# A change to a kernel

A Trainium2 kernel in raw Bass for eight cores. Each change is traced through the code before it is run; then its result is given, and at the end why.

## The inputs

From the reference program:

~~~python
D_MODEL = 1024
BATCH = 8
SEQ = 2048
DEPTH = 2
DEC_BATCH = 8
DEC_SEQ = 64
PAST_LEN = 2048
CHUNK = 64
EPS = 1e-6
N_BRANCH = 3
POOL_WINDOWS = (2, 4, 8, 16)
POOL_GROUPS = 4
POOL_GW = D_MODEL // 8
D_A = POOL_GROUPS * POOL_GW
POOL_HIST = 16 - 1
SGU_LEN = 128
SGU_GROUPS = 4
D_B = D_MODEL // 2
SGU_GW = D_B // SGU_GROUPS
GLA_HEADS = 4
GLA_DK = D_MODEL // 2 // GLA_HEADS
GLA_DV = D_MODEL // GLA_HEADS
D_CK = GLA_HEADS * GLA_DK
D_CV = GLA_HEADS * GLA_DV
GLA_RANK = 16
GLA_NORMALIZER = 16.0
GLA_BLOCK = CHUNK // 4
SPLIT_SIZES = (D_A, D_A, D_B, D_B, D_B, D_CK, D_CK, D_CV, D_CV, GLA_RANK, N_BRANCH * D_MODEL)
D_IN = 2 * D_A + 3 * D_B + 2 * D_CK + 2 * D_CV + GLA_RANK + N_BRANCH * D_MODEL
def setup_inputs(seed: int = 0) -> dict:
    key = jax.random.key(seed)
    ks = jax.random.split(key, 26)
    nrm = lambda k, shape, s: jax.random.normal(k, shape, jnp.float32) * s
    D = D_MODEL
    return {
        "x_prompt": nrm(ks[0], (BATCH, SEQ, D), 1.0),
        "x_sample": nrm(ks[1], (DEC_BATCH, DEC_SEQ, D), 1.0),
        "state_pool": nrm(ks[2], (DEPTH, DEC_BATCH, POOL_HIST, D_A), 1.0),
        "state_gla": nrm(ks[3], (DEPTH, DEC_BATCH, GLA_HEADS, GLA_DK, GLA_DV), 1.0),
        "c_prompt": nrm(ks[4], (BATCH, D), 1.0),
        "c_sample": nrm(ks[5], (DEC_BATCH, D), 1.0),
        "ada_w": nrm(ks[6], (DEPTH, D, 3 * D), 0.3 * D ** -0.5),
        "ada_b": nrm(ks[7], (DEPTH, 3 * D), 0.1),
        "pre_norm_g": 1.0 + nrm(ks[8], (DEPTH, D), 0.05),
        "post_norm_g": 1.0 + nrm(ks[9], (DEPTH, D), 0.05),
        "w_in": nrm(ks[10], (DEPTH, D, D_IN), D ** -0.5),
        "pool_w": nrm(ks[11], (DEPTH, POOL_GROUPS, POOL_GW, POOL_GW), POOL_GW ** -0.5),
        "pool_scale": 1.0 + nrm(ks[12], (DEPTH, D_A), 0.1),
        "sgu_norm_g": 1.0 + nrm(ks[13], (DEPTH, D_B), 0.05),
        "sgu_w": nrm(ks[14], (DEPTH, SGU_GROUPS, SGU_LEN, SGU_LEN), SGU_LEN ** -0.5),
        "sgu_b": 1.0 + nrm(ks[15], (DEPTH, SGU_GROUPS, SGU_LEN), 0.1),
        "gla_wa2": nrm(ks[16], (DEPTH, GLA_RANK, D_CK), GLA_RANK ** -0.5),
        "gla_ba": nrm(ks[17], (DEPTH, D_CK), 0.1),
        "gla_norm_g": 1.0 + nrm(ks[18], (DEPTH, GLA_DV), 0.05),
        "w_oa": nrm(ks[19], (DEPTH, D_A, D), D_A ** -0.5),
        "w_ob": nrm(ks[20], (DEPTH, D_B, D), D_B ** -0.5),
        "w_oc": nrm(ks[21], (DEPTH, D_CV, D), D_CV ** -0.5),
        "w_out": nrm(ks[22], (DEPTH, D, D), D ** -0.5),
    }
~~~

## The kernel

This version passes the check below. Parts that the changes do not touch are left out, as marked.

~~~python
import numpy as np
from contextlib import ExitStack
import concourse.bass as bass
import concourse.mybir as mybir
from concourse.bass_utils import run_bass_kernel_spmd
F32 = mybir.dt.float32
BF16 = mybir.dt.bfloat16
AF = mybir.ActivationFunctionType
ALU = mybir.AluOpType
D = 1024
TP = 2048
TS = 64
NT = TP + TS
DEPTH = 2
# ... lines 15 to 21 left out
NTILE = 17
TILES = [(t * 128, 128) for t in range(16)] + [(TP, TS)]
BLOCKS = [(0, 512, (0, 1, 2, 3)), (512, 512, (4, 5, 6, 7)), (1024, 512, (8, 9, 10, 11)),
          (1536, 512, (12, 13, 14, 15)), (TP, TS, (16,))]
HT_O = 0
YC_O = HT_O + 8 * NT * 2
MT_O = YC_O + 16 * NT * 2
CO_O = MT_O + 8 * NT * 2
WA_O = CO_O + 14336
SC_O = WA_O + 51200
EX_O = SC_O + 10240
ARENA_B = EX_O + 8192
def esize(dt):
    return 4 if dt == F32 else 2
class Region:
    def __init__(self, arena, start, end):
        self.arena, self.p, self.end = arena, start, end
    def __call__(self, shape, dt):
        n = 1
        for s in shape[1:]:
            n *= s
        nbytes = (n * esize(dt) + 31) // 32 * 32
        assert self.p + nbytes <= self.end, (self.p, nbytes, self.end)
        v = self.arena[:, self.p // 4:(self.p + nbytes) // 4]
        if dt != F32:
            v = v.bitcast(dt)
        v = v[:, 0:n]
        if len(shape) == 3:
            v = v.rearrange("p (a b) -> p a b", b=shape[2])
        elif len(shape) == 4:
            v = v.rearrange("p (a b c) -> p a b c", b=shape[2], c=shape[3])
        self.p += nbytes
        return v[0:shape[0]] if shape[0] < 128 else v
K8 = 8192
def weight_plan():
# ... lines 57 to 87 stand in the diff
    w(1, "u", 4 * K8, K8, ("M.full.p", 0, 7, 4, 2))
    w(1, "gb", 0 * K8, K8, ("O.full", 0, 16, 1))
# ... lines 90 to 100 left out
def emit_program(table):
# ... lines 102 to 106 left out
    xin = din("xin", [NT, D])
# ... lines 108 to 110 left out
    ada_w = din("ada_w", [DEPTH, D, 3 * D])
    ada_b = din("ada_b", [DEPTH, 3 * D])
    pre_g = din("pre_g", [DEPTH, D])
    post_g = din("post_g", [DEPTH, D])
# ... lines 115 to 136 left out
    with ExitStack() as es:
        arena = es.enter_context(nc.sbuf_tensor("arena", [128, ARENA_B // 4], F32))
        banks = [es.enter_context(nc.psum_tensor(f"bank{i}", [128, 512], F32)) for i in range(8)]
# ... lines 140 to 145 left out
        def ev(name, *key):
            s = sem(name)
            count[name] += 1
            table[key] = (name, count[name])
            return s, 1
        def evd(name, *key):
            s = sem(name)
            count[name] += 16
            table[key] = (name, count[name])
            return s, 16
        def at(*key):
            name, n = table.get(key, ("first_pass", 0))
            return sem(name), n
        def pbf(b):
            return banks[b][:, :].bitcast(BF16)
        def resident(o, k):
            return Region(arena, o, ARENA_B)([128, k, NT], BF16)
        hT, ycat, mT = resident(HT_O, 8), resident(YC_O, 16), resident(MT_O, 8)
        rc = Region(arena, CO_O, WA_O)
        ident_f = rc([128, 128], F32)
        ident_b = rc([128, 128], BF16)
        masku = rc([128, 128], F32)
# ... lines 168 to 173 stand in the diff
        sgug_bc = rc([128, 512], F32)
        glag_bc = rc([128, 256], F32)
# ... lines 176 to 178 left out
        e16 = rc([128, 1], F32)
        modcs = [rc([128, 24, 2], F32) for _ in range(2)]
# ... lines 181 to 200 stand in the diff
        tA = [r([128, 512], F32) for _ in range(2)]
# ... lines 202 to 221 left out
        vb = [r([128, 1024], BF16) for _ in range(2)]
# ... lines 223 to 230 left out
        Sb = r([128, 4, 256], BF16)
# ... lines 232 to 238 stand in the diff
        gsg = [r([128, 512], F32) for _ in range(3)]
# ... lines 240 to 246 left out
        xnb1 = [r([128, 1024], BF16) for _ in range(2)]
        tmod1 = r([128, 8, 128], F32)
        junk1 = r([128, 1024], BF16)
        r = Region(arena, SC_O, EX_O)
# ... lines 251 to 264 stand in the diff
                W[l, name] = f[:, 0:4096].rearrange("p (k n) -> p k n", n=256)
# ... lines 266 to 272 left out
        def fill(pe, of, key, until):
            b = ring[of][turn[of] % len(ring[of])]
            turn[of] += 1
            if b in emptied:
                pe.wait_ge(*at(*emptied[b]))
            emptied[b] = until
            bank_of[key] = b
            return b
        def bank(*key):
            return bank_of[key]
        def mm8(pe, out, lhs, rhs, n=8):
            for k in range(n):
                ins = pe.matmul(out, lhsT=lhs(k), rhs=rhs(k), start=(k == 0), stop=(k == n - 1))
            return ins
        def steps(n, order):
            for step in range(n + max(order)):
                for s in order:
# ... lines 290 to 296 stand in the diff
            bi, h = divmod(u, 4)
            return (bi, h) + BLOCKS[bi]
# ... lines 299 to 305 stand in the diff
            pe.wait_ge(*at("k.ident"))
            pe.wait_ge(*at("crow.silu"))
            b = fill(pe, "main", ("crow",), ("scT",))
            for k in range(8):
# ... lines 310 to 339 stand in the diff
            pe.wait_ge(*at("P0.xn", l, t))
            b = fill(pe, "main", ("tp", l, t), ("P0.md1", l, t))
            pv = pbf(b).rearrange("p (k t) -> p k t", t=128)
            for k in range(8):
                ins = pe.transpose(out=pv[:, k, 0:R], in_=xn[0:R, k * 128:(k + 1) * 128], identity=ident_b[0:R, 0:R])
            ins.then_inc(*ev("pe_P0", "P0.full", l, t))
        def pe_A(pe, l):
            wa, wg = W[l, "a"], W[l, "ga"]
            for _, s, it in steps(20, (2, 0)):
# ... lines 349 to 353 left out
                if s == 0:
# ... lines 355 to 368 left out
                    if it == 0:
                        pe.wait_ge(*at("w", l, "ga"))
# ... lines 371 to 376 stand in the diff
            bi, g = AORD[it // 4], it % 4
            c0, Wd, tl = BLOCKS[bi]
# ... lines 379 to 391 left out
        def pe_B(pe, l):
            wv, wu, wg = W[l, "vb"], W[l, "u"], W[l, "gb"]
            pe.wait_ge(*at("w", l, "vb"))
            for t in range(NTILE):
                c0, R = TILES[t]
                b = fill(pe, "main", ("B.v", l, t), ("B.vn", l, t) if t < 16 else ("B.vs", l))
                mm8(pe, banks[b][0:R, :], lambda k: hT[:, k, c0:c0 + R], lambda k: wv[:, k, :]).then_inc(
# ... lines 399 to 404 stand in the diff
            for it in range(20):
                bi, g = divmod(it, 4)
                c0, Wd, tl = BLOCKS[bi]
# ... lines 408 to 431 left out
        def pe_C(pe, l):
# ... lines 433 to 437 left out
            for s in range(-6, NTILE + 1):
# ... lines 439 to 501 left out
                if 0 <= s - 1 < NTILE:
# ... lines 503 to 506 left out
                    for c in range(8):
                        ins = pe.transpose(out=o[:, c, 0:R], in_=ycb[(s - 1) % 2][0:R, c * 128:(c + 1) * 128],
                                           identity=ident_b[0:R, 0:R])
                    ins.then_inc(*ev("pe_C", "C.full.y", l, s - 1))
            turn["main"] = turn["six"] % 6
            for it in range(20):
# ... lines 513 to 519 stand in the diff
            for dm in range(8):
                dp, dd = divmod(dm, 2)
# ... lines 522 to 525 left out
                for bi, (c0, Wd, tl) in enumerate(BLOCKS):
# ... lines 527 to 530 left out
                    if dm == 0:
                        pe.wait_ge(*at("G.y", l, 1, 4 * bi + 3))
                    for i in range(3):
                        b = fill(pe, "main", ("M.p", l, dm, bi, i), ("M.mul", l, dm, bi, i))
# ... lines 535 to 540 stand in the diff
            for _, s, t in steps(NTILE, OSTG if l == 0 else OSTG[5:]):
# ... lines 542 to 554 left out
                elif s == 2:
                    pe.wait_ge(*at("M.out", l, 7, min(t // 4, 4)))
                    for hf in range(2):
                        b = fill(pe, "main", ("O", l, t, hf), ("O.t", l, t, hf))
                        mm8(pe, banks[b][0:R, :], lambda k: mT[:, k, c0:c0 + R],
# ... lines 560 to 570 stand in the diff
                pe_C(pe, l)
                pe_M(pe, l)
                pe_O(pe, l)
# ... lines 574 to 587 stand in the diff
                           accum_out=P0[l][3][t % 4][0:R, 0:1]).then_inc(*ev("act_P0", "P0.sq", l, t))
        def act_nrm(act, l, t):
            c0, R = TILES[t]
            xa = xt[t % 8] if l == 0 else xo[t % NXO]
            sa = P0[l][3][t % 4]
            act.wait_ge(*at("P0.ms", l, t))
            act.activation(out=sa[0:R, 2:3], in_=sa[0:R, 1:2], func=AF.Ln, bias=epsc[0:R, :]).then_inc(
                *ev("act_P0", "P0.ln", l, t))
            act.wait_ge(*at("P0.ln", l, t))
            act.activation(out=sa[0:R, 2:3], in_=sa[0:R, 2:3], func=AF.Exp, scale=-0.5).then_inc(
                *ev("act_P0", "P0.rstd", l, t))
            act.wait_ge(*at("P0.rstd", l, t))
            if t >= 2:
                act.wait_ge(*at("P0.full", l, t - 2))
# ... lines 602 to 610 stand in the diff
                    continue
                bi, g = AORD[it // 4], it % 4
                c0, Wd, tl = BLOCKS[bi]
                if s == 0:
# ... lines 615 to 620 left out
                    act.activation(out=ab[:, 16:16 + Wd], in_=banks[bank("A.a", l, it)][:, 0:Wd],
                                   func=AF.Copy).then_inc(*ev("act_A", "A.copied", l, it))
                    act.wait_ge(*at("A.full.g", l, it))
                    if it >= 4:
# ... lines 625 to 630 stand in the diff
                        act.wait_ge(*at("A.pool", l, 4))
                    act.activation(out=orow[0:15, :], in_=banks[bank("A.o", l, bi)][0:15, :], func=AF.Copy).then_inc(
# ... lines 633 to 760 left out
        def act_O(act, l):
            act.wait_ge(*at("M.out", l, 7, 4))
            for _, s, t in steps(NTILE, OSTG if l == 0 else OSTG[5:]):
# ... lines 764 to 785 left out
                elif s == 2:
                    if t >= 5:
                        act.wait_ge(*at("O.t", l, t - 5, 1))
                    for hf in range(2):
# ... lines 790 to 792 left out
                        elif t > 0:
                            act.wait_ge(*at("O.sq", l, t - 1, 1))
                        act.activation(out=junko[0:R, :], in_=banks[bank("O", l, t, hf)][0:R, :], func=AF.Square,
# ... lines 796 to 806 stand in the diff
                act_C(act, l)
                act_M(act, l)
                act_O(act, l)
        def dve_setup(dve):
            dve.memset(ones_f, 1.0).then_inc(*ev("dve_setup", "ones"))
            dve.memset(epsc, EPS).then_inc(*ev("dve_setup", "ones"))
            dve.memset(onec, 1.0).then_inc(*ev("dve_setup", "ones"))
# ... lines 814 to 847 stand in the diff
            dve.wait_ge(*at("P0.sq", l, t))
            dve.tensor_scalar(out=sa[0:R, 1:2], in0=sa[0:R, 0:1], scalar1=1.0 / D, scalar2=None, op0=ALU.mult,
                              op1=ALU.bypass).then_inc(*ev("dve_P0", "P0.ms", l, t))
        def dve_md(dve, l, t):
            c0, R = TILES[t]
            sq = 0 if t < 16 else 1
            modc, tmod = modcs[l], P0[l][1]
            pv = pbf(bank("tp", l, t)).rearrange("p (k t) -> p k t", t=128)
            if t == 0:
                dve.wait_ge(*at("modc", l, 0))
            dve.wait_ge(*at("P0.full", l, t))
            if t >= 1:
                dve.wait_ge(*at("P0.hT", l, t - 1))
            dve.tensor_tensor(out=tmod[:, :, 0:R], in0=pv[:, :, 0:R],
                              in1=modc[:, 8:16, sq:sq + 1].broadcast_to([128, 8, R]), op=ALU.mult).then_inc(
                *ev("dve_P0", "P0.md1", l, t))
            dve.wait_ge(*at("P0.md1", l, t))
            dve.tensor_tensor(out=hT[:, :, c0:c0 + R], in0=tmod[:, :, 0:R],
                              in1=modc[:, 0:8, sq:sq + 1].broadcast_to([128, 8, R]), op=ALU.add).then_inc(
# ... lines 867 to 874 stand in the diff
                dve.wait_ge(*at("P0.full", 1, 16))
# ... lines 876 to 881 left out
            for _, s, it in steps(20, (2, 0)):
                if s is None:
                    continue
# ... lines 885 to 890 stand in the diff
                            dve.wait_ge(*at("A.full.h", l))
# ... lines 892 to 918 left out
                    if bi == 0:
                        dve.tensor_tensor(out=fx[:, 0:15], in0=src[:, 0:15], in1=invc[:, g * 16:g * 16 + 15],
                                          op=ALU.mult).then_inc(*ev("dve_A", "A.fx", l, it))
                        dve.wait_ge(*at("A.fx", l, it))
# ... lines 923 to 928 stand in the diff
                                             scalar=pscale[:, g:g + 1], in1=sga[it % 4][:, 0:Wd], op0=ALU.mult,
                                             op1=ALU.mult).then_inc(*ev("dve_A", "A.y", l, it))
        def dve_B(dve, l):
            dve.wait_ge(*at("small", l))
            for step, s, t in steps(NTILE, (1, 0)):
# ... lines 934 to 938 left out
                if s == 0:
# ... lines 940 to 942 left out
                    dve.bn_stats(out=st[0:R, 0:6], in_=pv[0:R, :]).then_inc(*ev("dve_B", "B.bn", l, t))
# ... lines 944 to 949 stand in the diff
                    if t == 16:
# ... lines 951 to 985 left out
            dve.tensor_tensor(out=yv, in0=yv, in1=banks[bank("G", l, hf, it)][:, 0:Wd], op=ALU.mult).then_inc(
                *ev("dve_G", "G.y", l, hf, it))
        def dve_C(dve, l):
# ... lines 989 to 1062 left out
                            *ev("dve_C", "C.yc", l, t, h))
            for it in range(20):
# ... lines 1065 to 1076 stand in the diff
                    for i in range(3):
# ... lines 1078 to 1085 left out
                        if i == 1:
                            dve.wait_ge(*at("M.mul", l, dm, bi, 1))
                            dve.tensor_tensor(out=tM[0][:, 0:Wd], in0=tM[0][:, 0:Wd], in1=tM[1][:, 0:Wd],
                                              op=ALU.add).then_inc(*ev("dve_M", "M.acc", l, dm, bi))
                    dve.wait_ge(*at("M.mul", l, dm, bi, 2))
# ... lines 1091 to 1096 stand in the diff
                if s is None:
# ... lines 1098 to 1102 left out
                elif s == 7:
                    dve_ms(dve, 1, t)
# ... lines 1105 to 1110 stand in the diff
                                *ev("dve_O", "O.idg", l, t))
                        dve.wait_ge(*at("O.G", l, t, 1))
# ... lines 1113 to 1120 left out
                elif s == 3:
# ... lines 1122 to 1125 left out
                    dve.tensor_scalar(out=sa[0:R, 3:4], in0=sa[0:R, 2:3], scalar1=1.0 / D, scalar2=None, op0=ALU.mult,
# ... lines 1127 to 1139 stand in the diff
                dve_C(dve, l)
# ... lines 1141 to 1177 left out
        def pool_C(pool, l):
            pool.wait_ge(*at("B.sgu", l))
            for s in range(-4, NTILE):
# ... lines 1181 to 1189 left out
                if 0 <= t < 15:
                    pool.wait_ge(*at("C.el", l, 4 * (t // 4) + 3))
                    for h in range(4):
                        pool.wait_ge(*at("C.T", l, t, h))
                        pool.tensor_scalar(out=Sb[:, h, :], in0=Tf[:, h, :], scalar1=elast[:, t, h:h + 1], scalar2=None,
                                           op0=ALU.mult).then_inc(*ev("pool_C", "C.S", l, t))
                if t == 15:
                    pool.wait_ge(*at("C.S0", l))
                    pool.tensor_copy(out=Sb2, in_=T2).then_inc(*ev("pool_C", "C.S", l, 15))
        def pool_A(pool, l):
            for it in range(20):
                bi, g = AORD[it // 4], it % 4
                if bi < 3:
                    pool.wait_ge(*at("A.d", l, it))
                    pool.tensor_copy(out=carry[:, g:g + 1], in_=tA[it % 2][:, 511:512]).then_inc(
                        *ev("pool_A", "A.carry", l, bi, g))
                    pool.tensor_copy(out=abuf[g][:, 0:16], in_=abuf[g][:, 512:528]).then_inc(
                        *ev("pool_A", "A.tail", l, bi, g))
        def pool_program(pool):
# ... lines 1209 to 1215 left out
            def load_to(l, name):
                while True:
                    e = WP[todo[0]]
                    load_weight(pool, e)
# ... lines 1220 to 1226 stand in the diff
                pool_A(pool, l)
                load_to(l, "k")
                load_to(l, ("gc", 1))
                pool_C(pool, l)
                if l + 1 < DEPTH:
# ... lines 1232 to 1243 left out
        def sp_small(sp, l):
# ... lines 1245 to 1260 left out
            sp.dma_start(out=glag_bc, in_=gla_g[l].partition_broadcast(128)).then_inc(*evd("small", "small", l))
            if l == 0:
# ... lines 1263 to 1285 stand in the diff
                for bi in (4, 3):
# ... lines 1287 to 1294 left out
                sp.dma_start(out=o_gla[l, 0].rearrange("h d v -> d h v"), in_=Tf).then_inc(*evd("o_gla", "C.gla", l, 15))
                sp.wait_ge(*at("C.fin", l, 16))
# ... lines 1297 to 1303 stand in the diff
                for t in range(NTILE + lag):
# ... lines 1305 to 1345 left out
    table = {}
# ... lines 1347 to 1398 left out
~~~

## The check

Each version is built for the chip and then run in the instruction-level simulator with its race detector on. The run must end, and the outputs must be finite and agree with the reference within bounds. A version can fail by a data race, a semaphore race, a deadlock, NaN or inf, wrong values, a read of memory that it has not written, or a refusal by the build. The simulator fills memory that was never written with NaN and refuses most reads of bytes that still belong to an earlier tile.

## Change 1, to the kernel above

~~~diff
--- before.py
+++ after.py
@@ -57,31 +57,31 @@
     plan = []
     def w(l, name, off, size, *after):
         plan.append((l, name, off, size, after))
-    for c in range(6):
-        w(0, ("ada", c), c * K8, K8)
-    w(0, "a", 0 * K8, K8, ("ada.full", 0, 0))
-    w(0, "ga", 1 * K8, K8, ("ada.full", 0, 1))
-    w(0, "vb", 2 * K8, K8, ("ada.full", 0, 2))
-    w(0, "u", 3 * K8, K8, ("ada.full", 0, 3))
-    w(0, "gb", 4 * K8, K8, ("ada.full", 0, 4))
+    w(0, "a", 0 * K8, K8, ("adaw", 4))
+    w(0, "ga", 1 * K8, K8)
+    w(0, "vb", 2 * K8, K8, ("x", 0, 11))
+    w(0, "u", 3 * K8, K8, ("x", 0, 15))
+    w(0, "gb", 4 * K8, K8)
     w(0, "zl", 6 * K8, 2048, ("zeros",))
-    w(0, "q", 5 * K8, K8, ("ada.full", 0, 5))
+    w(0, "q", 5 * K8, K8)
     w(0, "k", 0 * K8, K8, ("A.full.a", 0, 19))
     w(0, "vc", 1 * K8, 2 * K8, ("A.full.g", 0, 19), ("B.full.v", 0, 16))
     w(0, ("gc", 0), 3 * K8, K8, ("B.full.u", 0, 19))
     w(0, ("gc", 1), 4 * K8, K8, ("B.full.g", 0, 19))
-    w(1, ("ada", 0), 5 * K8, K8, ("C.full.q", 0, 19))
-    w(1, ("ada", 1), 0 * K8, K8, ("C.full.k", 0, 19))
-    w(1, ("ada", 2), 1 * K8, K8, ("C.full.v", 0, 16, 1))
-    w(1, ("ada", 3), 2 * K8, K8, ("C.full.v", 0, 16, 1))
-    w(1, ("ada", 4), 5 * K8, K8, ("ada.full", 1, 0))
-    w(1, ("ada", 5), 0 * K8, K8, ("ada.full", 1, 1))
-    w(0, ("m", 0), 0, 20480, ("ada.full", 1, 5), ("ada.full", 1, 2), ("ada.full", 1, 3))
-    w(0, ("m", 1), 20480, 20480, ("ada.full", 1, 3), ("G.full", 0, 0, 19), ("G.full", 0, 1, 19))
+    w(0, ("m", 0), 0, 20480, ("C.full.k", 0, 19), ("C.full.v", 0, 16, 1))
+    w(0, ("m", 1), 20480, 20480, ("C.full.v", 0, 16, 1), ("G.full", 0, 0, 19), ("G.full", 0, 1, 19))
+    w(0, ("ada", 4), -1, K8, ("C.full.y", 0, 16), ("C.sq", 0, 16, 3))
+    w(0, ("ada", 5), -1, K8, ("adac.full", 0))
     w(0, ("m", 2), 0, 20480, ("M.full.p", 0, 1, 4, 2))
-    w(1, "a", 5 * K8, K8, ("ada.full", 1, 4))
+    w(1, ("ada", 0), -1, K8, ("adac.full", 1))
+    w(1, ("ada", 1), -1, K8, ("adac.full", 2))
+    w(1, "a", 5 * K8, K8, ("C.full.q", 0, 19))
     w(0, ("m", 3), 20480, 20480, ("M.full.p", 0, 3, 4, 2))
+    w(1, ("ada", 2), -1, K8, ("adac.full", 3))
+    w(1, ("ada", 3), -1, K8, ("adac.full", 4))
     w(0, "wout", 0, 2 * K8, ("M.full.p", 0, 5, 4, 2))
+    w(1, ("ada", 4), -1, K8, ("adac.full", 5))
+    w(1, ("ada", 5), -1, K8, ("adac.full", 6))
     w(1, "zl", 6 * K8, 2048, ("C.full.z", 0, 4))
     w(1, "ga", 2 * K8, K8, ("M.full.p", 0, 7, 4, 2))
     w(1, "vb", 3 * K8, K8, ("M.full.p", 0, 7, 4, 2))
@@ -168,6 +168,9 @@
         invc = rc([128, 64], F32)
         ones_f = rc([128, 128], F32)
         scT = rc([128, 8, 2], BF16)
+        scTf = rc([128, 8, 2], F32)
+        adcs = [rc([128, 40], F32) for _ in range(2)]
+        smask = rc([128, 512], BF16)
         pool_wb = rc([128, 4, 128], BF16)
         WT = rc([128, 4, 128], BF16)
         pscale = rc([128, 4], F32)
@@ -181,20 +184,18 @@
         epsc = rc([128, 1], F32)
         onec = rc([128, 1], F32)
         crow = Region(arena, SC_O, EX_O)([2, 1024], F32)
-        stgs, mods, preg2s, postg2s = [], [], [], []
-        for l in range(DEPTH):
-            r = Region(arena, YC_O if l == 0 else MT_O, CO_O)
-            mods.append(r([2, 3072], F32))
-            preg2s.append(r([2, 1024], F32))
-            postg2s.append(r([2, 1024], F32))
-            r = Region(arena, SC_O + 4096, EX_O) if l == 0 else Region(arena, MT_O + 24576, CO_O)
-            stgs.append(r([128, 4, 128], F32))
-        r = Region(arena, YC_O + 24576, CO_O)
+        stgs = [Region(arena, SC_O + 4096, EX_O)([128, 4, 128], F32), Region(arena, MT_O + 24576, CO_O)([128, 4, 128], F32)]
+        r = Region(arena, YC_O, MT_O)
+        modr = r([2, 2048], F32)
+        adr = [r([40, 128], F32) for _ in range(2)]
+        r = Region(arena, YC_O + 4 * NT * 2, MT_O)
         xt = [r([128, 1024], F32) for _ in range(8)]
-        xnb0 = [r([128, 1024], BF16) for _ in range(2)]
-        tmod0 = r([128, 8, 128], F32)
+        xnb0 = [r([128, 1024], BF16) for _ in range(4)]
         junk0 = r([128, 1024], BF16)
-        st00 = [r([128, 4], F32) for _ in range(4)]
+        ssx = r([128, 17], F32)
+        rsx = r([128, 17], F32)
+        r = Region(arena, MT_O, CO_O)
+        adach = [r([128, 2048], F32) for _ in range(4)]
         r = Region(arena, MT_O, CO_O)
         abuf = [r([128, 528], F32) for _ in range(4)]
         abS = [r([128, 80], F32) for _ in range(4)]
@@ -232,7 +233,6 @@
         ktok = [r([128, 512], BF16) for _ in range(2)]
         attm = [r([128, 4, 128], BF16) for _ in range(2)]
         r = Region(arena, EX_O, ARENA_B)
-        smask = r([128, 512], BF16)
         ycb = [r([128, 1024], BF16) for _ in range(2)]
         junkc = [r([128, 256], BF16) for _ in range(2)]
         r = Region(arena, SC_O, EX_O)
@@ -251,14 +251,15 @@
         stO = [r([128, 8], F32) for _ in range(5)]
         junko = r([128, 512], BF16)
         st01 = [r([128, 4], F32) for _ in range(4)]
-        P0 = [(xnb0, tmod0, junk0, st00), (xnb1, tmod1, junk1, st01)]
+        P0 = [None, (xnb1, tmod1, junk1, st01)]
         WP = weight_plan()
         def wflat(off, size):
             o = WA_O + off
             return arena[:, o // 4:(o + size) // 4].bitcast(BF16)
+        ada_slot = Region(arena, EX_O, ARENA_B)([128, 4096], BF16)
         W, WG = {}, {}
         for l, name, off, size, _ in WP:
-            f = wflat(off, size)
+            f = wflat(off, size) if off >= 0 else ada_slot
             if name == "zl":
                 W[l, name] = f.rearrange("p (k n) -> p k n", n=128)
             elif isinstance(name, tuple) and name[0] == "m":
@@ -290,7 +291,9 @@
                     if 0 <= step - s < n:
                         yield step, s, step - s
                 yield step, None, None
-        P0_L0 = (6, 5, 4, 3, 2, 0)
+        XSEQ = (0, 1, 2, 3, 4, 5, 6, 7, 8, 9, 10, 11, 16, 12, 13, 14, 15)
+        XLATE = (8, 9, 10, 11, 16, 12, 13, 14, 15)
+        ADAC = ((0, 4), (0, 5), (1, 0), (1, 1), (1, 2), (1, 3), (1, 4), (1, 5))
         OSTG = (10, 9, 8, 7, 6, 5, 4, 3, 2, 0)
         NU = 20
         def unit(u):
@@ -299,7 +302,7 @@
         def of_tile(buf, t):
             bi, j = divmod(t, 4)
             return buf[bi % 2][:, :, j * 128:j * 128 + TILES[t][1]]
-        AORD = (0, 4, 1, 2, 3)
+        AORD = (0, 1, 2, 4, 3)
         def hist(l, t):
             return 0 if t < 16 else 1
         def pe_setup(pe):
@@ -310,30 +313,62 @@
                 ins = pe.transpose(out=banks[b][:, 2 * k:2 * k + 2], in_=crow[0:2, k * 128:(k + 1) * 128],
                                    identity=ident_f[0:2, 0:2])
             ins.then_inc(*ev("pe_setup", "crow.full"))
+            pe.wait_ge(*at("adr"))
+            b = fill(pe, "main", ("adr",), ("adc",))
+            for l in range(DEPTH):
+                ins = pe.transpose(out=banks[b][:, l * 64:l * 64 + 40], in_=adr[l], identity=ident_f[0:40, 0:40])
+            ins.then_inc(*ev("pe_setup", "adr.full"))
         def pe_small(pe, l):
             pe.wait_ge(*at("stg", l))
             b = fill(pe, "main", ("WT", l), ("WT", l))
             for g in range(4):
                 ins = pe.transpose(out=banks[b][:, g * 128:(g + 1) * 128], in_=stgs[l][:, g, :], identity=ident_f)
             ins.then_inc(*ev("pe_setup", "WT.full", l))
-        def pe_ada(pe, l):
+        def pe_x0(pe, t):
+            c0, R = TILES[t]
+            pe.wait_ge(*at("P0.xn", 0, t))
+            b = fill(pe, "main", ("tp", 0, t), ("P0.raw", 0, t))
+            pv = pbf(b).rearrange("p (k t) -> p k t", t=128)
+            for k in range(8):
+                ins = pe.transpose(out=pv[:, k, 0:R], in_=xnb0[xslot(t)][0:R, k * 128:(k + 1) * 128],
+                                   identity=ident_b[0:R, 0:R])
+            ins.then_inc(*ev("pe_P0", "P0.full", 0, t))
+        def pe_head(pe):
+            pe.wait_ge(*at("identb"))
             pe.wait_ge(*at("scT"))
-            for cg in range(6):
-                pe.wait_ge(*at("w", l, ("ada", cg)))
-                b = fill(pe, "main", ("ada", l, cg), ("ada.add", l, cg))
-                wv = W[l, ("ada", cg)]
-                mm8(pe, banks[b][0:2, :], lambda k: scT[:, k, :], lambda k: wv[:, k, :]).then_inc(
-                    *ev("pe_ada", "ada.full", l, cg))
-                if cg == 3:
-                    pe_cols(pe, l, 0, 16, ("ada.pre", l))
-            pe_cols(pe, l, 16, 24, ("ada.post", l))
-        def pe_cols(pe, l, j0, j1, ready):
-            pe.wait_ge(*at(*ready))
-            b = fill(pe, "main", ("cols", l, j0), ("modc", l, j0))
-            for j in range(j0, j1):
-                ins = pe.transpose(out=banks[b][:, 2 * j:2 * j + 2], in_=mods[l][0:2, j * 128:(j + 1) * 128],
+            for t in range(4):
+                pe_x0(pe, t)
+            ab = [fill(pe, "main", ("ada", 0, cg), ("ada.row", cg)) for cg in range(4)]
+            for c in range(8):
+                pe.wait_ge(*at("adaw", c))
+                for cg in range(4):
+                    ins = pe.matmul(banks[ab[cg]][0:2, :], lhsT=scTf[:, c, :], rhs=adach[c % 4][:, cg * 512:(cg + 1) * 512],
+                                    start=(c == 0), stop=(c == 7))
+                    if c == 7:
+                        ins.then_inc(*ev("pe_ada", "ada.full", 0, cg))
+                if c < 7:
+                    ins.then_inc(*ev("pe_ada", "ada.mm", c))
+                if c < 4:
+                    pe_x0(pe, 4 + c)
+            pe.wait_ge(*at("ada.row", 1))
+            pe.wait_ge(*at("ada.row", 3))
+            b = fill(pe, "main", ("cols",), ("modc", 0, 0))
+            for j in range(16):
+                ins = pe.transpose(out=banks[b][:, 2 * j:2 * j + 2], in_=modr[0:2, j * 128:(j + 1) * 128],
                                    identity=ident_f[0:2, 0:2])
-            ins.then_inc(*ev("pe_ada", "cols.full", l, j0))
+            ins.then_inc(*ev("pe_ada", "cols.full"))
+        def pe_late(pe, it):
+            for t in {5: (8, 9, 10, 11), 8: (16, 12, 13, 14), 9: (15,)}.get(it, ()):
+                pe_x0(pe, t)
+        def pe_adac(pe, i):
+            l, cg = ADAC[i]
+            pe.wait_ge(*at("w", l, ("ada", cg)))
+            wv = W[l, ("ada", cg)]
+            b = fill(pe, "main", ("adac", i), ("adac.add", i))
+            for j in range(4):
+                ins = mm8(pe, banks[b][:, 2 * j:2 * j + 2], lambda k: wv[:, k, j * 128:(j + 1) * 128],
+                          lambda k: scT[:, k, :])
+            ins.then_inc(*ev("pe_ada", "adac.full", i))
         def pe_tp(pe, l, t):
             c0, R = TILES[t]
             xn = P0[l][0][t % 2]
@@ -371,6 +406,8 @@
                     b = fill(pe, "main", ("A.g", l, it), ("A.silu", l, it))
                     mm8(pe, banks[b][:, 0:Wd], lambda k: wg[:, k, gs], lambda k: hT[:, k, c0:c0 + Wd]).then_inc(
                         *ev("pe_A", "A.full.g", l, it))
+                    if l == 0:
+                        pe_late(pe, it)
                 elif it < 18:
                     pe_A_y(pe, l, it)
         def pe_A_y(pe, l, it):
@@ -399,6 +436,8 @@
                     *ev("pe_B", "B.full.v", l, t))
                 if t in (0, 1):
                     pe_A_y(pe, l, 18 + t)
+                if t == 2 and l == 0:
+                    pe_small(pe, 0)
             pe.wait_ge(*at("WT", l))
             pe.wait_ge(*at("w", l, "u"))
             pe.wait_ge(*at("w", l, "gb"))
@@ -513,7 +552,6 @@
                 pe_gc(pe, l, 0, it)
             if l + 1 < DEPTH:
                 pe_small(pe, l + 1)
-                pe_ada(pe, l + 1)
             for it in range(20):
                 pe_gc(pe, l, 1, it)
         def pe_M(pe, l):
@@ -535,6 +573,8 @@
                         mm8(pe, banks[b][:, 0:Wd], lambda k: wo[:, KOFF[i] + k, ds],
                             lambda k: ycat[:, KOFF[i] + k, c0:c0 + Wd], KN[i]).then_inc(
                             *ev("pe_M", "M.full.p", l, dm, bi, i))
+                if l == 0:
+                    pe_adac(pe, dm)
         def pe_O(pe, l):
             wo = W[l, "wout"]
             pe.wait_ge(*at("w", l, "wout"))
@@ -560,11 +600,7 @@
                             lambda k: wo[:, k, hf * 512:(hf + 1) * 512]).then_inc(*ev("pe_O", "O.full", l, t, hf))
         def pe_program(pe):
             pe_setup(pe)
-            pe_small(pe, 0)
-            pe_ada(pe, 0)
-            for _, s, t in steps(NTILE, P0_L0):
-                if s == 5:
-                    pe_tp(pe, 0, t)
+            pe_head(pe)
             for l in range(DEPTH):
                 pe_A(pe, l)
                 pe_B(pe, l)
@@ -574,14 +610,56 @@
         def act_setup(act):
             act.wait_ge(*at("crow"))
             act.activation(out=crow, in_=crow, func=AF.Silu).then_inc(*ev("act_setup", "crow.silu"))
+            act.wait_ge(*at("ones"))
+        def act_x0_sq(act, t):
+            R = TILES[t][1]
+            act.wait_ge(*at("x", 0, t))
+            if XSEQ.index(t) >= 1:
+                act.wait_ge(*at("P0.sq", 0, XSEQ[XSEQ.index(t) - 1]))
+            act.activation(out=junk0[0:R, :], in_=xt[XSEQ.index(t) % 8][0:R, :], func=AF.Square,
+                           accum_out=ssx[0:R, t:t + 1]).then_inc(*ev("act_P0", "P0.sq", 0, t))
+        def act_x0_rstd(act, t0, t1, R):
+            act.wait_ge(*at("P0.sq", 0, max(range(t0, t1), key=XSEQ.index)))
+            act.activation(out=rsx[0:R, t0:t1], in_=ssx[0:R, t0:t1], func=AF.Ln, bias=epsc[0:R, :], scale=1.0 / D).then_inc(
+                *ev("act_P0", "P0.ln", 0, t0))
+            act.wait_ge(*at("P0.ln", 0, t0))
+            act.activation(out=rsx[0:R, t0:t1], in_=rsx[0:R, t0:t1], func=AF.Exp, scale=-0.5).then_inc(
+                *ev("act_P0", "P0.rstd", 0, t0))
+            for t in range(t0, t1):
+                table[("P0.rstd", 0, t)] = table[("P0.rstd", 0, t0)]
+        def act_x0_raw(act, t):
+            c0, R = TILES[t]
+            act.wait_ge(*at("P0.full", 0, t))
+            act.activation(out=hT[:, :, c0:c0 + R], in_=pbf(bank("tp", 0, t)).rearrange("p (k t) -> p k t", t=128)[:, :, 0:R],
+                           func=AF.Copy).then_inc(*ev("act_P0", "P0.raw", 0, t))
+        def act_head(act):
+            for _, s, t in steps(8, (3, 1, 0)):
+                if s == 0:
+                    act_x0_sq(act, t)
+                elif s == 1:
+                    act_x0_rstd(act, t, t + 1, 128)
+                elif s == 3:
+                    act_x0_raw(act, t)
+            for cg in (0, 1):
+                act.wait_ge(*at("ada.full", 0, cg))
+                act.activation(out=modr[:, cg * 512:(cg + 1) * 512], in_=banks[bank("ada", 0, cg)][0:2, :],
+                               func=AF.Copy).then_inc(*ev("act_ada", "ada.row", cg))
+        def act_late(act, it):
+            for t in {3: (8, 9), 4: (10, 11), 6: (16, 12), 7: (13, 14, 15)}.get(it, ()):
+                act_x0_sq(act, t)
+            if it == 4:
+                act_x0_rstd(act, 8, 12, 128)
+            if it == 7:
+                act_x0_rstd(act, 12, 16, 128)
+                act_x0_rstd(act, 16, 17, TS)
+            for t in {5: (8, 9, 10, 11), 9: (16, 12, 13, 14), 10: (15,)}.get(it, ()):
+                act_x0_raw(act, t)
         def act_sq(act, l, t):
             c0, R = TILES[t]
             xa = xt[t % 8] if l == 0 else xo[t % NXO]
             act.wait_ge(*(at("x", 0, t) if l == 0 else at("O.add", 0, t)))
             if t >= 4:
                 act.wait_ge(*at("P0.xn", l, t - 4))
-            if l == 0 and t == 0:
-                act.wait_ge(*at("modc", 0, 16))
             if t >= 1:
                 act.wait_ge(*at("P0.sq", l, t - 1))
             act.activation(out=P0[l][2][0:R, :], in_=xa[0:R, :], func=AF.Square,
@@ -602,9 +680,7 @@
             act.activation(out=P0[l][0][t % 2][0:R, :], in_=xa[0:R, :], func=AF.Copy,
                            scale=sa[0:R, 2:3]).then_inc(*ev("act_P0", "P0.xn", l, t))
         def act_A(act, l):
-            if l == 0:
-                act.wait_ge(*at("P0.hT", 0, 16))
-            else:
+            if l == 1:
                 act.wait_ge(*at("O.full", 0, 16, 1))
             for _, s, it in steps(20, (2, 0)):
                 if s is None:
@@ -625,6 +701,8 @@
                         act.wait_ge(*at("A.y", l, it - 4))
                     act.activation(out=sga[it % 4][:, 0:Wd], in_=banks[bank("A.g", l, it)][:, 0:Wd],
                                    func=AF.Silu).then_inc(*ev("act_A", "A.silu", l, it))
+                    if l == 0:
+                        act_late(act, it)
                 elif bi in (3, 4) and g == 3:
                     act.wait_ge(*at("A.full.o", l, bi))
                     if bi == 3:
@@ -796,11 +874,7 @@
                                        accum_out=sa[0:R, hf:hf + 1]).then_inc(*ev("act_O", "O.sq", l, t, hf))
         def act_program(act):
             act_setup(act)
-            for _, s, t in steps(NTILE, P0_L0):
-                if s == 4:
-                    act_nrm(act, 0, t)
-                elif s == 2:
-                    act_sq(act, 0, t)
+            act_head(act)
             for l in range(DEPTH):
                 act_A(act, l)
                 act_B(act, l)
@@ -814,34 +888,78 @@
             dve.wait_ge(*at("crow.full"))
             dve.tensor_copy(out=scT, in_=banks[bank("crow")][:, 0:16].rearrange("p (k s) -> p k s", s=2)).then_inc(
                 *ev("dve_setup", "scT"))
+            dve.tensor_copy(out=scTf, in_=banks[bank("crow")][:, 0:16].rearrange("p (k s) -> p k s", s=2)).then_inc(
+                *ev("dve_setup", "scT"))
+            dve.wait_ge(*at("adr.full"))
+            for l in range(DEPTH):
+                dve.tensor_copy(out=adcs[l], in_=banks[bank("adr")][:, l * 64:l * 64 + 40]).then_inc(*ev("dve_setup", "adc"))
+        def xslot(t):
+            return XSEQ.index(t) % 4
+        def dve_x0_xn(dve, t):
+            R = TILES[t][1]
+            n = XSEQ.index(t)
+            dve.wait_ge(*at("P0.rstd", 0, t))
+            if n >= 4:
+                dve.wait_ge(*at("P0.full", 0, XSEQ[n - 4]))
+            dve.tensor_scalar(out=xnb0[n % 4][0:R, :], in0=xt[n % 8][0:R, :], scalar1=rsx[0:R, t:t + 1], scalar2=None,
+                              op0=ALU.mult, op1=ALU.bypass).then_inc(*ev("dve_P0", "P0.xn", 0, t))
+        def dve_x0_mod(dve, bi):
+            c0, Wd, tl = BLOCKS[bi]
+            sq = 1 if bi == 4 else 0
+            for t in tl:
+                dve.wait_ge(*at("P0.raw", 0, t))
+            for k in range(8):
+                dve.tensor_scalar(out=hT[:, k, c0:c0 + Wd], in0=hT[:, k, c0:c0 + Wd], scalar1=modcs[0][:, 8 + k, sq:sq + 1],
+                                  scalar2=modcs[0][:, k, sq:sq + 1], op0=ALU.mult, op1=ALU.add).then_inc(
+                    *ev("dve_P0", "P0.hT", 0, tl[-1]))
+        def dve_head(dve):
+            for t in range(8):
+                dve_x0_xn(dve, t)
+            for cg in (2, 3):
+                dve.wait_ge(*at("ada.full", 0, cg))
+                dve.tensor_copy(out=modr[:, cg * 512:(cg + 1) * 512], in_=banks[bank("ada", 0, cg)][0:2, :]).then_inc(
+                    *ev("dve_ada", "ada.row", cg))
+            dve.wait_ge(*at("cols.full"))
+            dve.wait_ge(*at("adc"))
+            mc, ad = modcs[0], adcs[0]
+            dve.tensor_tensor(out=mc[:, 0:16, :], in0=banks[bank("cols")][:, 0:32].rearrange("p (j s) -> p j s", s=2),
+                              in1=ad[:, 0:16].unsqueeze(2).broadcast_to([128, 16, 2]), op=ALU.add).then_inc(
+                *ev("dve_ada", "modc.add"))
+            dve.wait_ge(*at("modc.add"))
+            dve.scalar_tensor_tensor(out=mc[:, 8:16, :], in0=mc[:, 8:16, :], scalar=1.0,
+                                     in1=ad[:, 24:32].unsqueeze(2).broadcast_to([128, 8, 2]), op0=ALU.add,
+                                     op1=ALU.mult).then_inc(*ev("dve_ada", "modc", 0, 0))
+            dve.wait_ge(*at("modc", 0, 0))
+            dve_x0_mod(dve, 0)
+            dve_x0_mod(dve, 1)
+        def dve_late(dve, it):
+            for t in {5: (8, 9, 10, 11), 8: (16, 12, 13, 14), 9: (15,)}.get(it, ()):
+                dve_x0_xn(dve, t)
+            for bi in {7: (2,), 10: (4,), 11: (3,)}.get(it, ()):
+                dve_x0_mod(dve, bi)
+        def dve_adac(dve, i):
+            l, cg = ADAC[i]
+            j0 = cg * 4
+            mc, ad = modcs[l], adcs[l]
+            dve.wait_ge(*at("adac.full", i))
+            dve.tensor_tensor(out=mc[:, j0:j0 + 4, :], in0=banks[bank("adac", i)][:, 0:8].rearrange("p (j s) -> p j s", s=2),
+                              in1=ad[:, j0:j0 + 4].unsqueeze(2).broadcast_to([128, 4, 2]), op=ALU.add).then_inc(
+                *ev("dve_ada", "adac.add", i))
+            dve.wait_ge(*at("adac.add", i))
+            if 2 <= cg < 4:
+                dve.scalar_tensor_tensor(out=mc[:, j0:j0 + 4, :], in0=mc[:, j0:j0 + 4, :], scalar=1.0,
+                                         in1=ad[:, 16 + j0:20 + j0].unsqueeze(2).broadcast_to([128, 4, 2]), op0=ALU.add,
+                                         op1=ALU.mult).then_inc(*ev("dve_ada", "modc", l, 0))
+            elif cg >= 4:
+                dve.tensor_tensor(out=mc[:, j0:j0 + 4, :], in0=mc[:, j0:j0 + 4, :],
+                                  in1=ad[:, 16 + j0:20 + j0].unsqueeze(2).broadcast_to([128, 4, 2]), op=ALU.mult).then_inc(
+                    *ev("dve_ada", "modc", l, 16))
         def dve_small(dve, l):
             dve.wait_ge(*at("k.ident"))
             dve.wait_ge(*at("WT.full", l))
             dve.tensor_tensor(out=WT, in0=banks[bank("WT", l)][:, :].rearrange("p (g i) -> p g i", i=128),
                               in1=masku.unsqueeze(1).broadcast_to([128, 4, 128]), op=ALU.mult).then_inc(
                 *ev("dve_setup", "WT", l))
-        def dve_ada(dve, l):
-            mod = mods[l]
-            dve.wait_ge(*at("adarows", l))
-            for cg in range(6):
-                cs = slice(cg * 512, (cg + 1) * 512)
-                dve.wait_ge(*at("ada.full", l, cg))
-                dve.tensor_tensor(out=mod[:, cs], in0=banks[bank("ada", l, cg)][0:2, :], in1=mod[:, cs],
-                                  op=ALU.add).then_inc(*ev("dve_ada", "ada.add", l, cg))
-                if cg == 3:
-                    dve.wait_ge(*at("ada.add", l, 3))
-                    dve.scalar_tensor_tensor(out=mod[:, 1024:2048], in0=mod[:, 1024:2048], scalar=1.0, in1=preg2s[l],
-                                             op0=ALU.add, op1=ALU.mult).then_inc(*ev("dve_ada", "ada.pre", l))
-                    dve_cols(dve, l, 0, 16)
-            dve.wait_ge(*at("ada.add", l, 5))
-            dve.tensor_tensor(out=mod[:, 2048:3072], in0=mod[:, 2048:3072], in1=postg2s[l], op=ALU.mult).then_inc(
-                *ev("dve_ada", "ada.post", l))
-            dve_cols(dve, l, 16, 24)
-        def dve_cols(dve, l, j0, j1):
-            dve.wait_ge(*at("cols.full", l, j0))
-            dve.tensor_copy(out=modcs[l][:, j0:j1, :],
-                            in_=banks[bank("cols", l, j0)][:, 2 * j0:2 * j1].rearrange("p (j s) -> p j s", s=2)).then_inc(
-                *ev("dve_ada", "modc", l, j0))
         def dve_ms(dve, l, t):
             R = TILES[t][1]
             sa = P0[l][3][t % 4]
@@ -867,8 +985,6 @@
                 *ev("dve_P0", "P0.hT", l, t))
         def dve_A(dve, l):
             if l == 0:
-                dve.wait_ge(*at("P0.hT", 0, 16))
-                dve.wait_ge(*at("small", l))
                 dve.wait_ge(*at("k.ident"))
             else:
                 dve.wait_ge(*at("O.full", 0, 16, 1))
@@ -885,6 +1001,8 @@
                 bi, g = AORD[it // 4], it % 4
                 c0, Wd, tl = BLOCKS[bi]
                 if s == 0:
+                    if l == 0:
+                        dve_late(dve, it)
                     ab, w = (abuf if bi < 4 else abS)[g], POOL_W[g]
                     if bi == 4:
                         if g == 0:
@@ -923,6 +1041,8 @@
                         dve.tensor_tensor(out=d[:, 0:15], in0=fx[:, 0:15], in1=ab[:, 16:31], op=ALU.subtract).then_inc(
                             *ev("dve_A", "A.d", l, it))
                 else:
+                    if it == 0:
+                        dve.wait_ge(*at("small", l))
                     dve.wait_ge(*at("A.full.y", l, it))
                     dve.wait_ge(*at("A.silu", l, it))
                     dve.scalar_tensor_tensor(out=ycat[:, g, c0:c0 + Wd], in0=banks[bank("A.y", l, it)][:, 0:Wd],
@@ -944,6 +1064,8 @@
                     dve.wait_ge(*at("B.bn", l, t))
                     dve.bn_aggr(out=st[0:R, 6:8], in_=st[0:R, 0:6]).then_inc(*ev("dve_B", "B.var", l, t))
                 else:
+                    if t == 3 and l == 0:
+                        dve_small(dve, 0)
                     dve.wait_ge(*at("B.rstd", l, t))
                     dve.scalar_tensor_tensor(out=st[0:R, 9:10], in0=st[0:R, 6:7], scalar=-1.0, in1=st[0:R, 8:9],
                                              op0=ALU.mult, op1=ALU.mult).then_inc(*ev("dve_B", "B.nmr", l, t))
@@ -1065,12 +1187,9 @@
                 dve_gc(dve, l, 0, it)
             if l + 1 < DEPTH:
                 dve_small(dve, l + 1)
-                dve_ada(dve, l + 1)
             for it in range(20):
                 dve_gc(dve, l, 1, it)
         def dve_M(dve, l):
-            if l + 1 < DEPTH:
-                dve.wait_ge(*at("cols.full", l + 1, 16))
             dve.wait_ge(*at("C.gla", l, 16))
             for dm in range(8):
                 for bi, (c0, Wd, tl) in enumerate(BLOCKS):
@@ -1091,6 +1210,8 @@
                     dve.tensor_tensor(out=mT[:, dm, c0:c0 + Wd], in0=tM[0][:, 0:Wd], in1=tM[1][:, 0:Wd],
                                       op=ALU.add).then_inc(*ev("dve_M", "M.out", l, dm, bi))
                     dve.wait_ge(*at("M.out", l, dm, bi))
+                if l == 0:
+                    dve_adac(dve, dm)
         def dve_O(dve, l):
             dve.wait_ge(*at("M.full.p", l, 7, 4, 2))
             for _, s, t in steps(NTILE, OSTG if l == 0 else OSTG[5:]):
@@ -1105,6 +1226,7 @@
                 elif s == 4:
                     if t in (0, 16):
                         sq = 0 if t < 16 else 1
+                        dve.wait_ge(*at("modc", l, 16))
                         for k in range(8):
                             dve.tensor_scalar(out=idg[:, k, :], in0=ident_f, scalar1=modcs[l][:, 16 + k, sq:sq + 1],
                                               scalar2=None, op0=ALU.mult, op1=ALU.bypass).then_inc(
@@ -1127,13 +1249,7 @@
                                       op1=ALU.bypass).then_inc(*ev("dve_O", "O.ms", l, t))
         def dve_program(dve):
             dve_setup(dve)
-            dve_small(dve, 0)
-            dve_ada(dve, 0)
-            for _, s, t in steps(NTILE, P0_L0):
-                if s == 6:
-                    dve_md(dve, 0, t)
-                elif s == 3:
-                    dve_ms(dve, 0, t)
+            dve_head(dve)
             for l in range(DEPTH):
                 dve_A(dve, l)
                 dve_B(dve, l)
@@ -1220,7 +1336,7 @@
                     todo[0] += 1
                     if e[0:2] == (l, name):
                         break
-            load_to(0, ("ada", 5))
+            load_to(0, "ga")
             pool_small(pool, 0)
             load_to(0, "q")
             for l in range(DEPTH):
@@ -1263,23 +1379,34 @@
                 sp.wait_ge(*at("zeros"))
             sp.dma_start(out=wa2a[0:16, :], in_=gla_wa2[l]).then_inc(*evd("wa2", "wa2", l))
             sp.dma_start(out=wa2a[16:17, :], in_=gla_ba[l].rearrange("(o n) -> o n", o=1)).then_inc(*evd("wa2", "wa2", l))
-        def sp_adarows(sp, l):
-            sp.dma_start(out=mods[l], in_=ada_b[l].partition_broadcast(2)).then_inc(*evd("adarows", "adarows", l))
-            sp.dma_start(out=preg2s[l], in_=pre_g[l].partition_broadcast(2)).then_inc(*evd("adarows", "adarows", l))
-            sp.dma_start(out=postg2s[l], in_=post_g[l].partition_broadcast(2)).then_inc(*evd("adarows", "adarows", l))
+        def sp_adarows(sp):
+            for l in range(DEPTH):
+                for r0, src, n in ((0, ada_b, 24), (24, pre_g, 8), (32, post_g, 8)):
+                    sp.dma_start(out=adr[l][r0:r0 + n, :], in_=src[l].rearrange("(j p) -> j p", p=128)).then_inc(
+                        *evd("adr", "adr"))
+        def sp_x0(sp, t):
+            c0, R = TILES[t]
+            n = XSEQ.index(t)
+            if n >= 8:
+                sp.wait_ge(*at("P0.xn", 0, XSEQ[n - 8]))
+            sp.dma_start(out=xt[n % 8][0:R, :], in_=xin[c0:c0 + R, :]).then_inc(*evd("x%d" % (n % 8), "x", 0, t))
         def sp_program(sp):
             sp.dma_start(out=crow, in_=c2).then_inc(*evd("crow", "crow"))
             for dst, src in ((ident_f, k_ident), (masku, k_masku), (invc, k_invc), (e16, k_e16)):
                 sp.dma_start(out=dst, in_=src).then_inc(*evd("consts", "k.ident"))
+            sp_adarows(sp)
+            for t in range(8):
+                sp_x0(sp, t)
+            for c in range(8):
+                if c >= 4:
+                    sp.wait_ge(*at("ada.mm", c - 4))
+                sp.dma_start(out=adach[c % 4], in_=ada_w[0][c * 128:(c + 1) * 128, 0:2048]).then_inc(
+                    *evd("adaw%d" % (c % 4), "adaw", c))
+            for t in XLATE[0:4]:
+                sp_x0(sp, t)
             sp_small(sp, 0)
-            sp_adarows(sp, 0)
-            for t in range(NTILE):
-                c0, R = TILES[t]
-                if t == 0:
-                    sp.wait_ge(*at("w", 0, ("ada", 3)))
-                if t >= 8:
-                    sp.wait_ge(*at("P0.xn", 0, t - 8))
-                sp.dma_start(out=xt[t % 8][0:R, :], in_=xin[c0:c0 + R, :]).then_inc(*evd("x%d" % (t % 8), "x", 0, t))
+            for t in XLATE[4:]:
+                sp_x0(sp, t)
             for l in range(DEPTH):
                 sp.wait_ge(*at("A.full.g", l, 0))
                 sp.dma_start(out=hrow[0:15, :], in_=spool[l]).then_inc(*evd("hrow", "A.hrow", l))
@@ -1297,7 +1424,6 @@
                 sp.dma_start(out=o_gla[l, 1].rearrange("h d v -> d h v"), in_=T2).then_inc(*evd("o_gla", "C.gla", l, 16))
                 if l + 1 < DEPTH:
                     sp_small(sp, l + 1)
-                    sp_adarows(sp, l + 1)
                 src, dst = (xin, x1s) if l == 0 else (x1s, y)
                 sp.wait_ge(*at("M.full.p", l, 7, 4, 2))
                 lag = 5
~~~

### Trace

1. The hunks in order.
- `weight_plan`: the layer-0 ada loads leave the weight area. `a` waits ("adaw", 4), `vb` waits ("x", 0, 11), `u` waits ("x", 0, 15). Later ada blocks go to a new slot (off -1).
- Constants: `scTf`, `adcs` and `smask` are added to the CO region.
- Buffers: `modr`, `adr`, `xt` and `xnb0` are carved from YC, `adach` from MT, `ada_slot` from EX.
- Orders: `XSEQ`, `XLATE` and `ADAC` are new, and `AORD` becomes (0, 1, 2, 4, 3).
- PE: `pe_x0`, `pe_head`, `pe_late` and `pe_adac` are new. `pe_small(0)` moves into B.
- ACT and DVE: head, late and adac parts are new, and the full waits on ("P0.hT", 0, 16) go.
- Pool: the first load stops at "ga". "q" is still loaded before the layer loop.
- SP: `sp_x0` follows `XSEQ`, and the `adaw` chunks come between the first eight x tiles and `XLATE`.

2. Space. YC from `xt`: 8*4096 + 4*2048 + 2048 + 96 + 96 = 43200 bytes, of 12*4224 = 50688. `modr` and `adr` take 8192 + 1024 = 9216, below the 16896 at which `xt` starts. `adach` is 32768 of 33792. `ada_slot` is exactly 8192. CO grows by 1024 + 64 + 320 = 1408, and its other contents are partly left out, so that total cannot be formed.

3. Ada column layout. `adr` rows 0-23 hold ada_b, 24-31 pre_g and 32-39 post_g. `dve_adac` reads `16 + j0`: 24 for cg 2 and 32 for cg 4, so both land on the right gains. All six DMAs count into "adr", and the wait takes the total of 96, so partial arrivals cannot pass it.

4. Head accumulation. Four groups stay open over c = 0..7, each in its own bank. The Trainium skill's PSUM page says a starting matmul clears bits only in its own bank and quadrants, so the groups do not disturb each other. The ring list is left out; with eight banks, tiles 4..7 take banks 2..5 while ada holds 6, 7, 0 and 1, so no fill waits on an open group.

5. `adach` reuse. SP waits `at("ada.mm", c - 4)` before chunk c >= 4, and that increment sits on the last of the four matmuls of chunk c - 4. The skill's TensorE page states that matmuls complete in program order, so the slot is free.

6. Late x tiles. `XSEQ.index(15)` is 16, so `sp_x0(15)` runs `sp.wait_ge(*at("P0.xn", 0, XSEQ[8]))`, and XSEQ[8] = 8. The x load of tile 15 therefore needs P0.xn of tile 8.
- P0.xn 8 comes from `dve_late` at it = 5, after DVE has finished its it = 4 work.
- It also waits P0.rstd 0 8, which `act_x0_rstd(act, 8, 12, 128)` makes in `act_late` at it = 4, after ACT's copy and Silu of it = 4.
Tile 11 is index 11 and waits only P0.xn 3, a head tile, so `vb` is freed early.

7. Does the Pool queue depend on tile 15 too early? `pool_program` runs `load_to(0, "ga")`, `pool_small(pool, 0)`, `load_to(0, "q")`, then the layer loop with `pool_A(pool, l)`. From `vb` to "q" the plan is vb, u, gb, zl, q. `load_weight(pool, e)` is issued on Pool, and `u` carries `("x", 0, 15)`. Its body is left out, but the plan's last field has no other use in the printed lines. So Pool stands at `u` until x of tile 15 has landed, and only then reaches `pool_A(0)`.

8. What needs `pool_A(0)`? Under the new `AORD`, it = 4 is block 1, group 0. Under the old order it was block 4, which uses `abS` and no carry from Pool.
- ACT at it = 4 writes `ab[:, 16:16 + Wd]` with `ab = abuf[0]`, so columns 16..527.
- Pool's tail copy reads `abuf[g][:, 512:528]` of block 0 and writes columns 0..15, the history that block 1 needs.
- The other Pool product of block 0 is `carry[:, 0:1]`.
The exact waits of ACT and DVE stand in left-out lines. The copy at it = 4 would overwrite the tail's source unless it waits for "A.tail" 0 0. DVE's window sums of block 1 read history that only `pool_A` makes and start from its `carry`, so they need "A.tail" and "A.carry". The table keys ("A.carry", bi, g) and ("A.tail", bi, g) exist for such waits, and the passing kernel, where block 1 comes at it = 8, needs them too.

9. Closing the chain with numbers.
- Pool: blocked at `u` on x 15, before `pool_A`'s first trip (bi = 0, g = 0).
- SP: x 15 blocked on P0.xn 8.
- DVE: P0.xn 8 is at it = 5, behind its own it = 4 work on block 1 and behind rstd 8.
- ACT: rstd 8 is behind the copy of it = 4, which needs the tail of (0, 0).
- The tail of (0, 0) is `pool_A`'s first trip.
This is a cycle: Pool → SP → DVE → ACT → Pool. Could another load release it? x 15 is the last of `XLATE` and has one source, and Pool is one in-order queue. Before the change, Pool's early loads waited only on ada.full and zeros, which the setup met without `pool_A`. Nothing in the printed lines breaks the cycle.

10. Remaining places. `xnb0` slots: tile 16 has index 12, slot 0, and waits P0.full 8; tile 15 waits P0.full 16, which PE issues at it = 8. The `orow` order, block 4 then block 3, still matches SP's `for bi in (4, 3)`. `ada_slot` overlaps `ycb` and `junkc`; its first load waits C.full.y 16 and C.sq 16 3, and later ones wait adac.full of the preceding block. `stgs[0]` now lives through A in SC; the A buffers possibly there are left out, so no finding rests on it.

11. The forecast: the cycle is fixed by program order on four queues and is met on every schedule, early in layer 0's A phase, before any output is written. Were the left-out tail waits absent, a race on `abuf` would follow instead, but a passing kernel must hold them. The run is expected to stop with Pool waiting for x of tile 15.

Verdict before the run: it deadlocks (chance of passing: 7 in 100).

### Result

The version deadlocked.

~~~text
DeadlockException: Deadlock detected!
simulate(): machine quiescent with 5 timeline(s) still parked — deadlock:
  Core 0: PL waits for SP, SP waits for DVE, DVE waits for PL.
  Core 0: PL is stuck at I-18397 (EventSemaphore, just before kernel.py:1287): x0 (Sem159) is 32 and must be >= 48. SP I-19114 (DMACopy, kernel.py:1392) would add 16, but comes 1 instruction after I-19113, where SP is stuck.
  Core 0: SP is stuck at I-19113 (EventSemaphore, just before kernel.py:1392): dve_P0 (Sem106) is 24 and must be >= 25. DVE I-14540 (TensorScalarPtr, kernel.py:904) would add 1, but comes 33 instructions after I-14507, where DVE is stuck; 83 more instructions would add to it.
  Core 0: DVE is stuck at I-14507 (EventSemaphore, just before kernel.py:1028): pool_A (Sem167) is 0 and must be >= 1. PL I-18404 (TensorCopy, kernel.py:1320) would add 1, but comes 7 instructions after I-18397, where PL is stuck; 47 more instructions would add to it.
  Core 0: PE is stuck at I-280 (EventSemaphore, just before kernel.py:420): dve_A (Sem119) is 17 and must be >= 21. DVE I-14508 (TensorScalarPtr, kernel.py:1028) would add 1, but comes 1 instruction after I-14507, where DVE is stuck; 150 more instructions would add to it.
  Core 0: ACT is stuck at I-10989 (EventSemaphore, just before kernel.py:697): pool_A (Sem167) is 0 and must be >= 2. PL I-18404 (TensorCopy, kernel.py:1320) would add 1, but comes 7 instructions after I-18397, where PL is stuck; 47 more instructions would add to it.
~~~

## Trying a fix

Steps 7 and 9 found this. PL I-18397 is the wait of `u` (x0 is 32, needs 48); SP needs dve_P0 25, which is P0.xn 8. The closing link is DVE I-14507 on pool_A >= 1; ACT (>= 2) is only parked beside it. `pool_A(0)` has to precede the load of `u`.

~~~diff
--- before.py
+++ after.py
@@ -1339,5 +1339,5 @@
             load_to(0, "ga")
             pool_small(pool, 0)
-            load_to(0, "q")
+            load_to(0, "vb")
             for l in range(DEPTH):
                 pool_A(pool, l)
~~~

Pool's last early wait becomes x of tile 11, which needs only P0.xn 3 from the head. `pool_A(0)` then feeds ACT and DVE, and `load_to(l, "k")` takes u, gb, zl, q and k in unchanged plan order. No A step needs those weights, so no new cycle appears. The risk is what the deadlock hid: `tA` reuse under the new `AORD`, and aliases of SC, MT and EX buffers in left-out lines. Chance of passing: 66 in 100.

The patched version passed the check.

The run confirms that the loop is gone and that the `tA` reuse and aliases which the forecast feared do not fail; the patched version was not run on a chip. It cures the fault. It gives up the overlap of the u, gb, zl and q loads with `pool_A(0)`. "needs only P0.xn 3" is too narrow: SP's queue also puts `adaw` chunk 7, hence `ada.mm` 3, before tile 11.

## Why change 1 failed

An in-order queue may not wait, ahead of its own work, for progress that needs that work. The rule comes from the code's queue order and the message. Before the change, Pool's loads ahead of `pool_A` waited on ada.full and zeros only. A chip would hang too: the Trainium skill's page on hangs names unsatisfiable semaphore waits.

The trace in hindsight. The forecast was right. Steps 6 to 9 decided it, and they hold.

The message's loop is shorter than step 9's arrows: DVE parks on Pool directly at it = 2. The ACT branch is real as well: P0.xn 8 needs rstd 8, which stands behind ACT's own wait on Pool. So "only parked beside it" in the try is too weak.

Step 7 inferred that `load_weight` waits on the plan's last field, and step 8 inferred the carry and tail waits; both rested on left-out lines, and the result bears out the first and the tail wait, while DVE's wait on Pool already stands at it = 2, before block 1. Step 11's conditional `abuf` race is moot, because the waits exist. Its "instead" was also wrong: without the tail wait, DVE's carry wait alone would still have closed the loop. Step 4's eight-bank ring was assumed, and neither run shows its list.

The patched version keeps the x waits on `vb` and `u`, so the wait as such does not make the loop: it took the wait and the place of `u` in Pool's queue together.

To carry over. When a load on an in-order queue gains a wait on a later stage's progress, follow that stage back through every queue and check that none of it needs work standing behind the load. Redo this when the block order also changes, as `AORD` did here.
